# A change to a kernel

A Trainium2 kernel in Tile. Each change is traced through the code before it is run; then its result is given, and at the end why.

## The inputs

From the reference program:

~~~python
D_MODEL = 1024
BATCH = 1
SEQ = 1024
DEPTH = 2
CHUNK = 64
N_MIXERS = 2
EPS = 1e-6
RET_HEADS = 4
RET_QK_DIM = D_MODEL // RET_HEADS
RET_V_DIM = 2 * D_MODEL // RET_HEADS
RET_QK_WIDTH = RET_HEADS * RET_QK_DIM
RET_WIDTH = RET_HEADS * RET_V_DIM
ROPE_BASE = 10000.0
ATT_HEADS = 16
ATT_HEAD_DIM = 2 * D_MODEL // ATT_HEADS
ATT_WIDTH = ATT_HEADS * ATT_HEAD_DIM
LEFT_CHUNKS = 8
BAND = (LEFT_CHUNKS + 1) * CHUNK
MAX_REL = 2 * CHUNK
N_RET_LAYERS = (DEPTH + 1) // 2
N_ATT_LAYERS = DEPTH // 2
DEPTH_2 = 1
POOL_WINDOWS = (2, 4, 8, 16)
POOL_WIDTH = D_MODEL // 2
POOL_GROUP = POOL_WIDTH // len(POOL_WINDOWS)
N_HEADS = 8
QK_NOPE = 64
QK_ROPE = 32
QK_HEAD = QK_NOPE + QK_ROPE
V_HEAD = 64
ATTN_WIDTH = N_HEADS * V_HEAD
Q_LORA = D_MODEL // 4
KV_LORA = D_MODEL // 8
MIX_WIDTH = POOL_WIDTH + ATTN_WIDTH
IN_SPLITS = (POOL_WIDTH, POOL_WIDTH, Q_LORA, KV_LORA, QK_ROPE, ATTN_WIDTH)
IN_WIDTH = sum(IN_SPLITS)
ROPE_THETA = 10000.0
Q_BLOCK = 128
def setup_inputs(seed=0):
    out = dict(first_inputs(seed))
    for name, value in second_inputs(seed + 1).items():
        if name != "x":
            out[name + "_2"] = value
    return out
def setup_inputs(seed=0):
    import zlib
    import numpy as np
    out = dict(_drawn_inputs(seed))
    spreads = {}
    factors = {'att_q_g': 8.0,
     'att_k_g': 8.0,
     'att_rel_bias': 2.772,
     'ada_b_2': 6.256,
     'norm_g_2': 6.959,
     'pool_scale_2': 8.0,
     'g_q_lat_2': 8.0,
     'w_uq_2': 5.587,
     'g_kv_lat_2': 8.0,
     'g_qnorm_2': 8.0,
     'g_knorm_2': 8.0}
    for name, (base, spread) in spreads.items():
        noise = np.random.default_rng([zlib.crc32(name.encode()), seed]).standard_normal(out[name].shape)
        drawn = base * np.exp(spread * noise) if base else spread * noise
        out[name] = __import__('jax').numpy.asarray(drawn.astype(out[name].dtype))
    for name, factor in factors.items():
        out[name] = (out[name] * factor).astype(out[name].dtype)
    return out
~~~

## The kernel

This version passes the check below. Parts that the changes do not touch are left out, as marked.

~~~python
import itertools
import math
from contextlib import ExitStack
import numpy as np
import concourse.bass as bass
import concourse.tile as tile
from concourse import mybir
from concourse.masks import make_identity
from concourse._compat import with_exitstack
F32 = mybir.dt.float32
F32R = mybir.dt.float32r
I32 = mybir.dt.int32
# ... lines 13 to 15 left out
DRAM = bass.MemoryType.DRAM
PSUM = bass.MemoryType.PSUM
P = 128
S = 1024
D = 1024
NT = S // P
# ... lines 22 to 30 left out
def _split_const(v, bits, n):
    parts = []
    for _ in range(n - 1):
        e = math.floor(math.log2(abs(v)))
        q = 2.0 ** (e - bits + 1)
        part = math.floor(v / q) * q
        parts.append(part)
        v -= part
    parts.append(float(np.float32(v)))
    return parts
PI_PARTS = _split_const(TWO_PI, 8, 4)
def _shape_consts():
# ... lines 43 to 55 stand in the diff
    edge = np.ones((4, 16), np.float32)
    for gi, w in enumerate((2, 4, 8, 16)):
        for t in range(8):
            lo, hi = max(t - w // 2, 0), t + (w - w // 2)
            edge[gi, t] = w / (hi - lo)
            tt = S - 8 + t
            lo, hi = tt - w // 2, min(tt + (w - w // 2), S)
            edge[gi, 8 + t] = w / (hi - lo)
    return {"k_dec": dec, "k_inv0": inv0, "k_inv2": inv2, "k_edge": edge.reshape(1, 64)}
_CONSTS = _shape_consts()
GAMMA = [1.0 - 2.0 ** (-5.0 - h) for h in range(4)]
@with_exitstack
def trio_kernel(ctx: ExitStack, tc: tile.TileContext, a: dict, out: bass.AP):
    nc = tc.nc
    uid = [0]
    def nm(s):
        uid[0] += 1
        return f"{s}_{uid[0]}"
    hp = ctx.enter_context(tc.tile_pool(name="hp", bufs=16))
    gp = ctx.enter_context(tc.tile_pool(name="gp", bufs=1))
    pst = {}
    dp = ctx.enter_context(tc.tile_pool(name="dp", bufs=1, space=DRAM))
    PS_MAIN = {"pj": 3, "ot": 1, "b1": 2, "b2": 1}
    PS_ATT = {"ot": 1, "b1": 3, "b2": 2}
    def open_psum(cfg):
        g = tc.tile_pool(name=nm("ps"), bufs=1, space=PSUM, reuse_waits="tile")
# ... lines 82 to 84 left out
    def bank(tag="pj"):
        return pst["ps"].tile([P, 512], F32, tag=tag, name=nm(tag), bufs=pst["cfg"][tag])
    def bank2():
        return pst["ps"].tile([P, 2, 512], F32, tag="b2", name=nm("b2"), bufs=pst["cfg"]["b2"])
    open_psum(PS_MAIN)
    def f5(cols=512):
        return gp.tile([P, 512], F32, tag="f5", name=nm("f5"), bufs=6)[:, :cols]
# ... lines 92 to 98 stand in the diff
    nc.vector.memset(ones, 1.0)
    nhalf = col(8, "nhalf")
    nc.vector.memset(nhalf, -0.5)
    halfpi = col(1, "halfpi")
    nc.vector.memset(halfpi, math.pi / 2)
    def tt(eng, o, i0, i1, op):
        eng.tensor_tensor(o, i0, i1, op=op)
    def sub_lo(eng, lo, src, hi):
        return eng.tensor_tensor(lo, src, hi.bitcast(F32), op=ALU.subtract)
    def rows_to_cols(dst, dram_rows, n, raw=False):
        r = gp.tile([32, P], F32, tag="rows", name=nm("rows"), bufs=2)
        nc.sync.dma_start(r[:n], dram_rows)
        ps = bank("b1")
        nc.tensor.transpose(ps[:, :n], r[:n, :], ident[:n, :n])
        nc.vector.tensor_copy(dst, ps[:, :n])
    def rstd_of(dst, ssq, inv_n, n):
        t = small(8)
        nc.gpsimd.tensor_scalar(t[:, :n], ssq, inv_n, EPS, op0=ALU.mult, op1=ALU.add)
        nc.gpsimd.tensor_tensor(dst, t[:, :n], nhalf[:, :n], op=ALU.pow)
    def stage(shape):
        return gp.tile(shape, F32, tag="wst", name=nm("wst"), bufs=2)
    def w_tile(shape):
        return (gp.tile(shape, F32R, tag="whi", name=nm("whi"), bufs=4),
                gp.tile(shape, F32R, tag="wlo", name=nm("wlo"), bufs=4))
    def split_w(st, shape, eng=None):
# ... lines 124 to 127 left out
    def load_w(src):
        for k0 in range(0, KB, 4):
            st = stage([P, 4, 256])
# ... lines 131 to 141 left out
        for _ in g:
            pass
    def merge(ga, ta, gb, tb, rest=False):
        done_a = done_b = 0.0
        while True:
            first = done_a / ta <= done_b / tb
            c = next(ga if first else gb, None)
            if c is None:
                if not rest:
                    drain(gb if first else ga)
                return
            if first:
                done_a += c
            else:
                done_b += c
# ... lines 157 to 159 left out
    def proj_t(hT, src, done):
        bg_slot()
        wt = list(load_w(src))
        for half in range(2):
            tk = slice(half * 512, half * 512 + 512)
            ps = [bank() for _ in range(2)]
            for k0, (hi, lo) in wt:
                for cb in range(2):
                    cs = slice(cb * P, cb * P + P)
# ... lines 169 to 175 left out
    def proj_n(hT, src, done):
        bg_slot()
        wt = list(load_w(src))
        for th in range(2):
            ps = [bank().rearrange("p (t c) -> p t c", t=2) for _ in range(2)]
            for k0, (hi, lo) in wt:
                for t4 in range(4):
                    t = 4 * th + t4
                    tk = slice(t * P, t * P + P)
                    o = ps[t4 // 2][:, t4 % 2, :]
# ... lines 186 to 191 left out
                    yield 0.65
                    if k0 == KB - 2 and t % 2 == 1:
                        done(2 * th + t4 // 2, ps[t4 // 2])
    def silu_cols(c_ap, name):
        cc = col(8, name)
        rows_to_cols(cc, c_ap.rearrange("o (k p) -> (o k) p", p=P), 8)
        th = small(8)
        nc.scalar.activation(th, cc, AF.Tanh, scale=0.5)
        cs = col(8, name + "s")
        nc.vector.scalar_tensor_tensor(cs, th, 1.0, cc, op0=ALU.add, op1=ALU.mult)
# ... lines 202 to 208 stand in the diff
            (eng or nc.sync).dma_start(st, src[:, 2 * k2:2 * k2 + 2, c0:c0 + 512])
            for i in range(2):
                k = 2 * k2 + i
                if k == 0:
                    nc.vector.tensor_scalar(acc, st[:, 0, :], cs[:, 0:1], None, op0=ALU.mult)
                else:
                    nc.vector.scalar_tensor_tensor(acc, st[:, i, :], cs[:, k:k + 1], acc, op0=ALU.mult, op1=ALU.add)
        br = (alloc() if alloc else gp.tile([P, 2, 512], F32, tag="ast", name=nm("ast"), bufs=1))[0:1, 0, :]
        nc.sync.dma_start(br, b[:, c0:c0 + 512])
        nc.vector.tensor_tensor(acc[0:1, :], acc[0:1, :], br, op=ALU.add)
        return acc
    def ada_cols(acc):
        ps = bank("b1")
        for i in range(4):
            nc.tensor.matmul(ps[:, i:i + 1], acc[:, i * P:i * P + P], ones[:, 0:1], start=True, stop=True)
        return ps
    mods = {}
    def ada_prep(l, c_ap, g_ap):
        mods[l] = dict(cs=silu_cols(c_ap, f"c{l}"), A=col(8, f"A{l}"), B=col(8, f"B{l}"), ng=col(8, f"ng{l}"))
        rows_to_cols(mods[l]["ng"], g_ap.rearrange("o (k p) -> (o k) p", p=P), 8)
    def ada_col_steps(l, w, b, alloc=None, eng=None):
        m = mods[l]
        for c in range(2):
            sl = slice(4 * c, 4 * c + 4)
            acc = ada_chunk(m["cs"], w, b, 1024 + 512 * c, alloc, eng)
# ... lines 234 to 236 left out
            acc = ada_chunk(m["cs"], w, b, 512 * c, alloc, eng)
# ... lines 238 to 240 left out
    def ada_gate_steps(l, w, b, gscale=1.0):
        g = gp.tile([P, D], F32, tag="gate", name=nm("gate"))
        mods[l]["gate"] = g
        for c in range(2):
            acc = ada_chunk(mods[l]["cs"], w, b, 2048 + 512 * c)
# ... lines 246 to 267 left out
    def norm_pair(pool, l, hT, xts, tp):
        m = mods[l]
        xns = []
        ssq = small(8)
# ... lines 272 to 275 left out
        rs = small(8)
# ... lines 277 to 293 left out
    def load_wout(src, nk, c, colscale, alloc, wt, eng=None):
        cs = slice(512 * c, 512 * c + 512)
        for kp in range(nk // 2):
            st = stage([P, 2, 512])
            nc.sync.dma_start(st, src[:, 2 * kp:2 * kp + 2, cs])
            for i in range(2):
                k = 2 * kp + i
                hi, lo = alloc(k)
                if colscale is None:
                    nc.scalar.copy(hi, st[:, i, :])
                    sub_lo(eng or nc.vector, lo, st[:, i, :], hi)
                else:
                    sc = colscale[:, k:k + 1]
                    nc.scalar.activation(hi, st[:, i, :], AF.Copy, scale=sc)
                    nc.vector.scalar_tensor_tensor(lo, st[:, i, :], sc, hi.bitcast(F32),
                                                   op0=ALU.mult, op1=ALU.subtract)
                wt.append((hi, lo))
            yield 1.0
# ... lines 312 to 314 left out
    def split_y(y, yf, n):
        nc.scalar.copy(y[:, 0], yf)
        sub_lo(nc.gpsimd if n % 2 else nc.vector, y[:, 1], yf, y[:, 0])
    def f5y():
        return f5().rearrange("p (k c) -> p k c", k=4)
# ... lines 320 to 328 stand in the diff
                nc.tensor.matmul(ps, y[:, 0, i, :], hi, start=(k == 0), stop=False)
                nc.tensor.matmul(ps, y[:, 0, i, :], lo, start=False, stop=False)
                nc.tensor.matmul(ps, y[:, 1, i, :], hi, start=False, stop=(k == nk - 1))
                if i % 2:
                    yield 1.3
        done(t, ps)
    def out_first(l, w_out, nk, ys, x_src, x_dst, colscale, env):
        wt = []
        drain(load_wout(w_out.rearrange("(k p) n -> p k n", p=P), nk, 0, colscale, hp_page, wt))
        def done(t, ps):
            rows = slice(t * P, t * P + P)
            tmp = f5()
            nc.vector.tensor_tensor(tmp, ps, mods[l]["gate"][:, 0:512], op=ALU.mult)
            xo = f5()
            nc.sync.dma_start(xo, x_src[rows, 0:512])
            nc.vector.tensor_tensor(xo, xo, tmp, op=ALU.add)
            nc.scalar.dma_start(x_dst[rows, 0:512], xo)
        for t in range(NT):
            yield from out_rows(nk, wt, ys, lambda: env["yt"](), t, done)
    def out_second(l, w_out, nk, ys, x_src, x_dst, colscale, nxt, first, env):
        cs = slice(512, 1024)
        with tc.tile_pool(name=nm("po"), bufs=1, reuse_waits="tile") as po:
            def alloc(k):
                if k < 4:
# ... lines 353 to 360 stand in the diff
            hT = alloc_hT() if nxt is not None else None
            xts = {}
            def done(t, ps):
                rows = slice(t * P, t * P + P)
                tmp = f5()
                nc.vector.tensor_tensor(tmp, ps, mods[l]["gate"][:, cs], op=ALU.mult)
                if nxt is None:
                    xo = f5()
                    nc.sync.dma_start(xo, x_src[rows, cs])
                    nc.vector.tensor_tensor(xo, xo, tmp, op=ALU.add)
                    nc.scalar.dma_start(x_dst[rows, cs], xo)
                    return
                xt = po.tile([P, D], F32, tag="xt", name=nm("xt"), bufs=2)
                nc.sync.dma_start(xt[:, :512], x_dst[rows, :512])
                nc.sync.dma_start(xt[:, 512:], x_src[rows, cs])
                nc.vector.tensor_tensor(xt[:, 512:], xt[:, 512:], tmp, op=ALU.add)
                nc.scalar.dma_start(x_dst[rows, cs], xt[:, 512:])
                xts[t] = xt
                if t % 2 == 1:
                    norm_pair(po, nxt, hT, [xts[t - 1], xts[t]], t // 2)
            for t in range(NT):
                drain(out_rows(nk, wt, ys, env["yt"], t, done))
        return hT
    def trig(ang, cos, sin, k):
        for _ in range(2):
# ... lines 386 to 389 left out
        nc.vector.tensor_scalar(ang, ang, 3.1415925, -3.1415925, op0=ALU.min, op1=ALU.max)
        nc.scalar.activation(sin, ang, AF.Sin)
        nc.scalar.activation(k, ang, AF.Abs)
# ... lines 393 to 399 stand in the diff
    hT = alloc_hT()
    with tc.tile_pool(name="l0", bufs=1, reuse_waits="tile") as lp:
        cosT = lp.tile([P, S], F32, tag="cs", name="cosT", bufs=2)
        sinT = lp.tile([P, S], F32, tag="cs", name="sinT", bufs=2)
        sg_st = [dp.tile([S, 512], F32, name=f"sg0_{h}") for h in range(4)]
        def qk_tile(dt=F32R):
            return lp.tile([P, S], dt, tag="qk", name=nm("qk"), bufs=8)
        x_tiles = []
        for t in range(NT):
            xt = qk_tile(F32)
            nc.scalar.dma_start(xt, x0[t * P:t * P + P, :])
            x_tiles.append(xt)
        m = mods[0]
        ab = lp.tile([P, 16], F32, tag="ab", name="ab")
        rows_to_cols(ab, a["ada_b"][0:1, 0:2048].rearrange("o (k p) -> (o k) p", p=P), 16)
        nc.vector.tensor_scalar(ab[:, 8:16], ab[:, 8:16], 1.0, None, op0=ALU.add)
# ... lines 416 to 422 stand in the diff
                    st = lp.tile([P, 2, 512], F32, tag="v", name=nm("ada0"), bufs=8)
                    nc.sync.dma_start(st, src[:, 2 * k2:2 * k2 + 2, c0:c0 + 512])
                    for i in range(2):
                        k = 2 * k2 + i
                        if k == 0:
                            nc.vector.tensor_scalar(acc, st[:, 0, :], m["cs"][:, 0:1], None, op0=ALU.mult)
                        else:
                            nc.vector.scalar_tensor_tensor(acc, st[:, i, :], m["cs"][:, k:k + 1], acc,
                                                           op0=ALU.mult, op1=ALU.add)
                ps = ada_cols(acc)
# ... lines 433 to 438 left out
        for tp in range(NT // 2):
            xns = x_tiles[2 * tp:2 * tp + 2]
            ssq = small(8)
            for i, xt in enumerate(xns):
                for j in range(2):
                    jk = f5()
                    nc.scalar.activation(jk, xt[:, 512 * j:512 * j + 512], AF.Square,
                                         accum_out=ssq[:, 2 * i + j:2 * i + j + 1])
# ... lines 447 to 450 left out
            rs = small(8)
# ... lines 452 to 454 left out
        def turn_x(k, q4, ps):
# ... lines 456 to 461 left out
            else:
                nc.scalar.activation(tmp, ps, AF.Identity, scale=A, bias=B)
            tk = slice(512 * q4, 512 * q4 + 512)
            nc.scalar.copy(hT[k][0][:, tk], tmp)
            return sub_lo(nc.vector if q4 or k % 2 else nc.gpsimd, hT[k][1][:, tk], tmp, hT[k][0][:, tk])
        for k in range(4):
            for q4 in range(2):
                turn_x(k, q4, bank("b1"))
        w = a["ret_w_in"][0]
        ada_prep(1, a["c"], a["norm_g"][1:2])
        bg.append(ada_col_steps(1, a["ada_w"][1], a["ada_b"][1:2]))
        bg.append(ada_gate_steps(0, a["ada_w"][0], a["ada_b"][0:1]))
        def gate_proj(h):
            for c in range(2):
                def done(tp, ps, c=c):
                    th = f5().rearrange("p (t c) -> p t c", t=2)
                    nc.scalar.activation(th, ps, AF.Tanh, scale=0.5)
                    nc.vector.scalar_tensor_tensor(th, th, 1.0, ps, op0=ALU.add, op1=ALU.mult)
                    nc.sync.dma_start(
                        sg_st[h][256 * tp:256 * tp + 256, 256 * c:256 * c + 256].rearrange("(t p) c -> p t c", p=P), th)
                yield from proj_n(hT, wcols(w, 4096 + 512 * h + 256 * c), done)
# ... lines 483 to 492 stand in the diff
                    tt(nc.vector, t4, p2, cosT[:, tk], ALU.mult)
                    tt(nc.vector, t1, t1, t2, ALU.subtract)
                    tt(nc.vector, t3, t3, t4, ALU.add)
                    for (hi, lo), src in zip(tl, (t1, t3)):
                        nc.scalar.copy(hi[:, tk], src)
                        sub_lo(nc.gpsimd, lo[:, tk], src, hi[:, tk])
                yield from proj_t(hT, wcols(w, base + 256 * h), done)
                res.append(tl)
            vt = [(lp.tile([P, 2, 512], F32R, tag="v", name=nm("vh"), bufs=8),
                   lp.tile([P, 2, 512], F32R, tag="v", name=nm("vl"), bufs=8)) for _ in range(4)]
            for c in range(2):
                cs = slice(256 * c, 256 * c + 256)
                def done(tp, ps, cs=cs):
                    nc.scalar.copy(vt[tp][0][:, :, cs], ps)
                    sub_lo(nc.vector, vt[tp][1][:, :, cs], ps, vt[tp][0][:, :, cs])
# ... lines 508 to 516 stand in the diff
                ps = bank("b1")[:, :256]
                for b, (kt, qt) in enumerate(((kk1, q1), (kk2, q2))):
                    nc.tensor.matmul(ps, kt[0][:, js], qt[0][:, qs], start=(b == 0), stop=False)
# ... lines 520 to 537 stand in the diff
                    isl = slice(P * i, P * i + P)
                    last = j == 2 * p + i
                    nc.tensor.matmul(o[:, i, :], sT[:, 0, isl], vh[:, j % 2, :], start=(j == 0), stop=False)
                    nc.tensor.matmul(o[:, i, :], sT[:, 0, isl], vl[:, j % 2, :], start=False, stop=False)
# ... lines 542 to 568 stand in the diff
                if n < len(seq):
                    p, j = seq[n]
                    live[p, j] = score(p, j)
# ... lines 572 to 579 stand in the diff
                    if pend:
                        store(*pend.pop(0))
                        yield 0.45
                    if j == 2 * p + 1:
                        pend += norm(p, outs[p])
            for x_ in pend:
                store(*x_)
                yield 0.45
        def gate_done(h, c):
            def done(tp, ps):
                th = f5().rearrange("p (t c) -> p t c", t=2)
                nc.scalar.activation(th, ps, AF.Tanh, scale=0.5)
                nc.vector.scalar_tensor_tensor(th, th, 1.0, ps, op0=ALU.add, op1=ALU.mult)
                nc.sync.dma_start(
                    sg_st[h][256 * tp:256 * tp + 256, 256 * c:256 * c + 256].rearrange("(t p) c -> p t c", p=P), th)
            return done
        def first_gate():
            wt = load_w(wcols(w, 4096))
            ps = [bank().rearrange("p (t c) -> p t c", t=2) for _ in range(3)]
            ps.append(bank("ot").rearrange("p (t c) -> p t c", t=2))
            for kp in range(2):
# ... lines 601 to 603 left out
                else:
                    for k in range(4, 8):
                        for q4 in range(2):
                            last = turn_x(k, q4, bank("b1"))
                for tp in range(4):
                    for k0, (hi, lo) in w2:
                        for i in range(2):
                            tk = slice((2 * tp + i) * P, (2 * tp + i) * P + P)
# ... lines 612 to 626 left out
        posi = lp.tile([P, S], I32, tag="v", name="posi", bufs=8)
        nc.sync.dma_start(posi, a["positions"].partition_broadcast(P))
        ang = lp.tile([P, S], F32, tag="v", name="ang", bufs=8)
        kk = lp.tile([P, S], F32, tag="v", name="kk", bufs=8)
# ... lines 631 to 639 stand in the diff
        pc2 = col(8, "pc2")
        nc.vector.tensor_copy(pc2, ps[:, :8])
        inv2 = col(16, "inv2")
        nc.sync.dma_start(inv2, a["k_inv2"].partition_broadcast(P))
        ang2 = f5(128).rearrange("p (t c) -> p t c", t=NT)
        k2 = f5(128).rearrange("p (t c) -> p t c", t=NT)
        nc.vector.tensor_tensor(ang2, pc2.unsqueeze(2).to_broadcast([P, NT, 16]),
                                inv2.unsqueeze(1).to_broadcast([P, NT, 16]), op=ALU.mult)
# ... lines 648 to 650 left out
        rows_to_cols(gn, a["ret_gn_g"].rearrange("o (k p) -> (o k) p", p=P), 16)
        nc.vector.tensor_scalar(gn, gn, 0.5, None, op0=ALU.mult)
        res = []
        drain(qkv_proj(0, res))
# ... lines 655 to 666 stand in the diff
                for _ in range(6):
                    next(ret)
                merge(ret, 32.0, first, 32.0, rest=True)
                drain(ret)
    hT = out_second(*po_args, 1, first, env)
    w = a["att_w_in"][0]
    rbd = dp.tile([16, P, 768], F32, name="rbd")
    rb1 = dp.tile([16, 768], F32, name="rb1")
    with tc.tile_pool(name="l1", bufs=1, reuse_waits="tile") as lp:
# ... lines 676 to 684 left out
        rows = gp.tile([32, P], F32, tag="rows", name=nm("rows"), bufs=2)
        nc.sync.dma_start(rows[0:1], a["att_q_g"])
        nc.sync.dma_start(rows[1:2], a["att_k_g"])
        ps = bank("b1")
        nc.tensor.transpose(ps[:, :2], rows[:2], ident[:2, :2])
# ... lines 690 to 696 left out
        def head_proj(h, res):
            hc = slice(h * P, h * P + P)
            tl = [(lp.tile([P, S], F32R, tag="qk", name=nm("qk"), bufs=8),
                   lp.tile([P, S], F32R, tag="qk", name=nm("qk"), bufs=8)) for _ in range(2)]
            def done_qk(tp, ps):
                ssq = small(8)
# ... lines 703 to 707 left out
                rs = small(8)
# ... lines 709 to 731 left out
            vh = lp.tile([P, NT, P], F32R, tag="v", name=nm("vh"), bufs=4)
            vl = lp.tile([P, NT, P], F32R, tag="v", name=nm("vl"), bufs=4)
            sgt = lp.tile([P, S], F32, tag="sg", name=nm("sg"), bufs=2)
# ... lines 735 to 765 left out
        def attention(h, res):
# ... lines 767 to 774 left out
            def score(t):
                j0 = max(0, t - 4)
                n_k = (t + 1 - j0) * P
                ts_ = slice(t * P, t * P + P)
# ... lines 779 to 786 left out
                st = lp.tile([P, 640], F32, tag="s", name=nm("s"), bufs=4)
# ... lines 788 to 803 left out
            def turn(p, g):
                js = keys(p)
                pp = bank("b1").rearrange("p (j t c) -> p j t c", j=2, t=2)
                for u in range(2):
                    j = js[2 * g + u]
                    for i in range(2):
                        st, j0 = probs[2 * p + i]
                        if j0 <= j <= 2 * p + i:
                            nc.tensor.transpose(pp[:, u, i, :], st[:, (j - j0) * P:(j - j0) * P + P], ident)
                        else:
                            nc.vector.memset(pp[:, u, i, :], 0.0)
                pT = lp.tile([P, 2, 2, 256], F32R, tag="pT", name=nm("pT"), bufs=3)
                ppf = pp.rearrange("p j t c -> p j (t c)")
                nc.scalar.copy(pT[:, 0], ppf)
                sub_lo(nc.vector, pT[:, 1], ppf, pT[:, 0])
                tr[p, g] = pT
            def value(p, g):
                js = keys(p)
                if g == 0:
                    acc_o[p] = bank("ot")[:, :256]
                ot, pT = acc_o[p], tr.pop((p, g))
                for u in range(2):
                    j = js[2 * g + u]
                    first, last = j == js[0], j == js[-1]
                    nc.tensor.matmul(ot, vh[:, j, :], pT[:, 0, u, :], start=first, stop=False)
# ... lines 829 to 838 stand in the diff
                if o_[0] == "S":
                    score(int(o_[1]))
                    yield 0.8
                elif o_[0] == "T":
                    turn(int(o_[1]), int(o_[2]))
                    yield 0.45
                else:
                    value(int(o_[1]), int(o_[2]))
                    yield 0.65
        res = []
        drain(head_proj(0, res))
        for h in range(16):
            if h < 14:
                nres = []
                merge(attention(h, res), 16.5, head_proj(h + 1, nres), 44.5)
                res = nres
            elif h == 14:
                nres = []
                att = attention(h, res)
                merge(att, 9.0, head_proj(h + 1, nres), 44.5, rest=True)
# ... lines 859 to 865 stand in the diff
                att = attention(h, res)
                merge(att, 16.5, first, 16.5, rest=True)
                drain(att)
    hT = out_second(*po_args, 2, first, env)
    w = a["w_in_2"][0]
    sg2d = dp.tile([512, S], F32, name="sg2d")
    with tc.tile_pool(name="l2", bufs=1, reuse_waits="tile") as lp:
        glat = col(3, "glat")
        rows = gp.tile([32, P], F32, tag="rows", name=nm("rows"), bufs=2)
        nc.sync.dma_start(rows[0:2], a["g_q_lat_2"].rearrange("o (k p) -> (o k) p", p=P))
        nc.sync.dma_start(rows[2:3], a["g_kv_lat_2"])
        ps = bank("b1")
        nc.tensor.transpose(ps[:, :3], rows[:3], ident[:3, :3])
# ... lines 879 to 892 stand in the diff
        nc.tensor.transpose(ps[:96, :2], grow, ident[:2, :2])
        gc2 = col(2, "gc2")
        nc.vector.tensor_copy(gc2[:96], ps[:96, :2])
# ... lines 896 to 898 left out
        def gain_tab(name, tab, which, c0):
            g_ = lp.tile([P, NT, 16], F32, tag=name, name=name)
            nc.vector.tensor_tensor(g_, tab, gqk[:, which, c0:c0 + 16].unsqueeze(1).to_broadcast([P, NT, 16]),
# ... lines 902 to 905 left out
        latT = [(lp.tile([P, S], F32R, tag="lat", name=nm("lat"), bufs=6),
                 lp.tile([P, S], F32R, tag="lat", name=nm("lat"), bufs=6)) for _ in range(3)]
        kr = lp.tile([P, NT, 32], F32, tag="kr", name="kr")
        kss = lp.tile([P, NT], F32, tag="kss", name="kss")
        for part, c0 in enumerate((1024, 1280)):
            def done(tp, ps, part=part):
                tk = slice(256 * tp, 256 * tp + 256)
                ssq = small(8)
                jk = f5()
                wd = 256 if part == 0 else 128
                for i in range(2):
                    nc.scalar.activation(jk[:, :wd], ps[:, i, :wd], AF.Square, accum_out=ssq[:, i:i + 1])
                    if part == 1:
                        t = 2 * tp + i
                        nc.scalar.activation(jk[:, 128:160], ps[:, i, 128:160], AF.Square, accum_out=kss[:, t:t + 1])
                rs = small(8)
                rstd_of(rs[:, :2], ssq[:, :2], 1.0 / wd, 2)
                ln = f5().rearrange("p (t c) -> p t c", t=2)
                for i in range(2):
                    nc.vector.tensor_scalar(ln[:, i, :wd], ps[:, i, :wd], rs[:, i:i + 1], None, op0=ALU.mult)
                if part == 1:
                    nc.vector.tensor_copy(kr[:, 2 * tp:2 * tp + 2, :], ps[:, :, 128:160])
                pt = bank("b1").rearrange("p (b t c) -> p b t c", b=2, t=2)
                for b in range(wd // P):
                    for i in range(2):
                        nc.tensor.transpose(pt[:, b, i, :], ln[:, i, b * P:b * P + P], ident)
                for b in range(wd // P):
                    hi, lo = latT[2 * part + b]
                    sc = glat[:, 2 * part + b:2 * part + b + 1]
                    src = pt[:, b].rearrange("p t c -> p (t c)")
                    nc.scalar.activation(hi[:, tk], src, AF.Copy, scale=sc)
                    nc.vector.scalar_tensor_tensor(lo[:, tk], src, sc, hi[:, tk].bitcast(F32),
                                                   op0=ALU.mult, op1=ALU.subtract)
            drain(proj_n(hT, wcols(w, c0), done))
# ... lines 940 to 951 left out
        def second_stage(g):
            st = stage([P, 2, 384])
# ... lines 954 to 957 left out
            st = stage([P, 512])
# ... lines 959 to 969 left out
                o = lp.tile([96, 2, 4, P], F32R, tag="t2", name=nm("t2"), bufs=3)
# ... lines 971 to 978 left out
            for t in range(NT):
# ... lines 980 to 999 left out
                ssq = small(8)
# ... lines 1001 to 1005 left out
                rs = small(8)
# ... lines 1007 to 1035 left out
        def gate_attn(c):
            def done(half, pg):
                for cb in range(2):
                    ps = pg[cb]
                    th = f5()
                    nc.scalar.activation(th, ps, AF.Tanh, scale=0.5)
                    nc.vector.scalar_tensor_tensor(th, th, 1.0, ps, op0=ALU.add, op1=ALU.mult)
                    r0 = 256 * c + 128 * cb
                    nc.sync.dma_start(sg2d[r0:r0 + P, 512 * half:512 * half + 512], th)
            yield from proj_t(hT, wcols(w, 1440 + 256 * c), done)
        merge(chain(gate_attn(0), gate_attn(1)), 41.5, chain(second_stage(0), second_stage(1)), 40.0)
        for c in range(2):
# ... lines 1048 to 1053 left out
            def done(half, pu, us=us):
                for cb in range(2):
                    nc.scalar.copy(us[cb][:, 8 + 512 * half:8 + 512 * half + 512], pu[cb])
            drain(proj_t(hT, wcols(w, 256 * c), done))
# ... lines 1058 to 1093 left out
            def done(half, pg, c=c, pooled=pooled):
                tk = slice(512 * half, 512 * half + 512)
                for cb in range(2):
                    gi = 2 * c + cb
                    ps = pg[cb]
                    th = f5()
                    nc.scalar.activation(th, ps, AF.Tanh, scale=0.5)
                    nc.vector.scalar_tensor_tensor(th, th, 1.0, ps, op0=ALU.add, op1=ALU.mult)
                    nc.gpsimd.tensor_tensor(th, th, pooled[cb][:, tk], op=ALU.mult)
                    for i in range(4):
                        nc.sync.dma_start(ys[2][4 * half + i][:, gi, :], th[:, P * i:P * i + P])
            drain(proj_t(hT, wcols(w, 512 + 256 * c), done))
# ... lines 1106 to 1108 left out
        def load_head(h):
            g, hh = divmod(h, 4)
            qk = []
# ... lines 1112 to 1121 left out
            sg = lp.tile([64, S], F32, tag="qkv", name=nm("sg"), bufs=2)
# ... lines 1123 to 1149 left out
        def turn(n, j2):
            pp = bank("b1").rearrange("p (j t c) -> p j t c", j=2, t=2)
# ... lines 1152 to 1160 left out
        def value(n, j2):
            h, p = divmod(n, 4)
            _, vv, sg = heads[h]
# ... lines 1164 to 1179 left out
            yf = f5(256)
# ... lines 1181 to 1217 left out
        def final_rows():
# ... lines 1219 to 1221 left out
            def loads(t):
# ... lines 1223 to 1225 left out
                yf = stage([P, 8, P])
                chained(yf[:, 0:n_k, :], ys[2][t][:, 0:n_k, :])
                for k4 in range(2):
                    y.append(lp.tile([P, 2, 4, P], F32R, tag=("v", "t2")[k4], name=nm("yt"), bufs=(2, 3)[k4]))
# ... lines 1230 to 1236 left out
            for t in range(NT):
                y, yf, xo, whole = nxt
# ... lines 1239 to 1244 left out
                for c, k in order:
# ... lines 1246 to 1256 left out
                    if k == 7:
                        cs = slice(512 * c, 512 * c + 512)
# ... lines 1259 to 1272 left out
        merge(att, 180.0, chain((10.0 for _ in range(5)), w0), 60.0)
# ... lines 1274 to 1302 left out
~~~

## The check

Each version is built for the chip and then run in the instruction-level simulator with its race detector on. The run must end, and the outputs must be finite and agree with the reference within bounds. A version can fail by a data race, a semaphore race, a deadlock, NaN or inf, wrong values, a read of memory that it has not written, or a refusal by the build. The simulator fills memory that was never written with NaN and refuses most reads of bytes that still belong to an earlier tile. Tile gives a tile its slot at its first write; tiles of one tag take their slots in the order in which the code first writes them, while other ready work may be reordered; a deadlock over slots is found when the kernel is built.

## Change 1, to the kernel above

~~~diff
--- before.py
+++ after.py
@@ -43,13 +43,13 @@
     gam = 1.0 - 2.0 ** (-5.0 - np.arange(4, dtype=np.float64))
     j = np.arange(P)[:, None]
     i = np.arange(P)[None, :]
-    dec = np.zeros((4, P, 3, P), np.float32)
+    dec = np.zeros((4, P, 2 * P + 8), np.float32)
     for h in range(4):
-        for d in range(3):
-            m = gam[h] ** np.abs(P * d + i - j)
-            if d == 0:
-                m = m * ((j // 64) <= (i // 64))
-            dec[h, :, d, :] = m / 16.0
+        dec[h, :, :P] = gam[h] ** (np.abs(i - j) - i) * ((j // 64) <= (i // 64)) / 16.0
+        dec[h, :, P:2 * P] = gam[h] ** (0 * i - j) / 16.0
+        for t in range(4):
+            dec[h, :, 2 * P + t] = gam[h] ** (512 - P * t - np.arange(P)) / 16.0
+            dec[h, :, 2 * P + 4 + t] = gam[h] ** (P * t + np.arange(P))
     f0 = np.power(10000.0, np.arange(0, 256, 2) / 256).astype(np.float32)
     inv0 = (np.float32(1.0) / f0).astype(np.float32).reshape(P, 1)
     inv2 = np.power(10000.0, -np.arange(0, 32, 2) / 32).astype(np.float32).reshape(1, 16)
@@ -92,7 +92,7 @@
     def col(n, name):
         return gp.tile([P, n], F32, tag=name, name=nm(name))
     def small(n, tag="sml"):
-        return gp.tile([P, n], F32, tag=tag, name=nm(tag), bufs=8)
+        return gp.tile([P, n], F32, tag=tag, name=nm(tag), bufs=8 if tag == "sml" else 6)
     ident = gp.tile([P, P], F32, tag="ident", name="ident")
     make_identity(nc, ident)
     ones = gp.tile([P, P], F32, tag="ones", name="ones")
@@ -202,7 +202,7 @@
         nc.vector.tensor_scalar(cs, cs, 0.5, None, op0=ALU.mult)
         return cs
     def ada_chunk(cs, w, b, c0, alloc=None, eng=None):
-        acc = gp.tile([P, 512], F32, tag="acc", name=nm("acc"), bufs=2)
+        acc = gp.tile([P, 512], F32, tag="acc", name=nm("acc"), bufs=1)
         src = w.rearrange("(k p) n -> p k n", p=P)
         for k2 in range(4):
             st = alloc() if alloc else gp.tile([P, 2, 512], F32, tag="ast", name=nm("ast"), bufs=1)
@@ -320,9 +320,8 @@
     def out_rows(nk, wt, ys, ytile, t, done):
         ps = bank()
         for k4 in range(nk // 4):
-            yf, y = ytile()
-            nc.sync.dma_start(yf, ys[t][:, 4 * k4:4 * k4 + 4, :])
-            split_y(y, yf, k4)
+            y = ytile()
+            nc.sync.dma_start(y.bitcast(F32), ys[t][:, :, 4 * k4:4 * k4 + 4, :])
             for i in range(4):
                 k = 4 * k4 + i
                 hi, lo = wt[k]
@@ -353,8 +352,7 @@
                     return w_tile([P, 512])
                 t = po.tile([P, 2, 512], F32R, tag="ow", name=nm("ow"), bufs=12)
                 return t[:, 0, :], t[:, 1, :]
-            env["yt"] = lambda: (po.tile([P, 4, P], F32, tag="yf", name=nm("yf"), bufs=4),
-                                 po.tile([P, 2, 4, P], F32R, tag="yt", name=nm("yt"), bufs=4))
+            env["yt"] = lambda: po.tile([P, 2, 4, P], F32R, tag="yt", name=nm("yt"), bufs=6)
             wt = []
             load = load_wout(w_out.rearrange("(k p) n -> p k n", p=P), nk, 1, colscale, alloc, wt)
             merge(first, env["left"], load, float(nk // 2))
@@ -393,7 +391,7 @@
         nc.scalar.activation(cos, k, AF.Sin, scale=-1.0, bias=halfpi[:, 0:1])
     x0 = a["x"][0]
     xs = [dp.tile([S, D], F32, name=f"xs{i}") for i in range(2)]
-    ys = [[dp.tile([P, nk, P], F32, name=f"ys{l}_{t}") for t in range(NT)] for l, nk in enumerate((16, 16, 8))]
+    ys = [[dp.tile([P, 2, 16, P] if l < 2 else [P, 8, P], F32, name=f"ys{l}_{t}") for t in range(NT)] for l in range(3)]
     ada_prep(0, a["c"], a["norm_g"][0:1])
     cos2 = gp.tile([P, NT, 16], F32, tag="cos2", name="cos2")
     sin2 = gp.tile([P, NT, 16], F32, tag="sin2", name="sin2")
@@ -416,7 +414,7 @@
         def ada_part(c):
             sl = slice(4 * c, 4 * c + 4)
             for c0 in (1024, 0):
-                acc = gp.tile([P, 512], F32, tag="acc", name=nm("acc"), bufs=2)
+                acc = lp.tile([P, 512], F32, tag="sT", name=nm("acc"), bufs=4)
                 src = a["ada_w"][0].rearrange("(k p) n -> p k n", p=P)
                 c0 += 512 * c
                 for k2 in range(4):
@@ -483,10 +481,14 @@
         def qkv_proj(h, res):
             for base in (0, 1024):
                 tl = [(qk_tile(), qk_tile()) for _ in range(2)]
-                def done(half, pp):
+                if base:
+                    raw = lp.tile([P, 2, 512], F32, tag="st", name=nm("raw"), bufs=2)
+                    res.append(raw)
+                def done(half, pp, base=base):
                     tk = slice(512 * half, 512 * half + 512)
                     p1, p2 = pp
-                    t1, t2, t3, t4 = f5(), f5(), f5(), f5()
+                    t1, t3 = (raw[:, 0, :], raw[:, 1, :]) if base and not half else (f5(), f5())
+                    t2, t4 = f5(), f5()
                     tt(nc.vector, t1, p1, cosT[:, tk], ALU.mult)
                     tt(nc.vector, t3, p1, sinT[:, tk], ALU.mult)
                     tt(nc.vector, t2, p2, sinT[:, tk], ALU.mult)
@@ -508,9 +510,26 @@
                 yield from proj_n(hT, wcols(w, 2048 + 512 * h + 256 * c), done)
             res.append(vt)
         def retention(h, res):
-            dec = lp.tile([P, 3, P], F32, tag="dec", name=nm("dec"))
+            dec = lp.tile([P, 2 * P + 8], F32, tag="dec", name=nm("dec"))
             nc.sync.dma_start(dec, a["k_dec"][h])
-            (q1, q2), (kk1, kk2), vt = res
+            (q1, q2), raw, (kk1, kk2), vt = res
+            def turn_k(j):
+                ps = bank("b1")
+                for b in range(2):
+                    nc.tensor.transpose(ps[:, b * P:b * P + P], raw[:, b, j * P:j * P + P], ident)
+                kT = lp.tile([P, 2, 256], F32R, tag="sT", name=nm("kT"), bufs=4)
+                sc = dec[:, 2 * P + j:2 * P + j + 1]
+                nc.scalar.activation(kT[:, 0, :], ps[:, :256], AF.Copy, scale=sc)
+                nc.vector.scalar_tensor_tensor(kT[:, 1, :], ps[:, :256], sc, kT[:, 0, :].bitcast(F32),
+                                               op0=ALU.mult, op1=ALU.subtract)
+                return kT
+            def grow_state(j, kT, o):
+                vh, vl = vt[j // 2]
+                for b in range(2):
+                    bs = slice(P * b, P * b + P)
+                    nc.tensor.matmul(o[:, b, :], kT[:, 0, bs], vh[:, j % 2, :], start=(j == 0), stop=False)
+                    nc.tensor.matmul(o[:, b, :], kT[:, 0, bs], vl[:, j % 2, :], start=False, stop=False)
+                    nc.tensor.matmul(o[:, b, :], kT[:, 1, bs], vh[:, j % 2, :], start=False, stop=(j == 3))
             def score(p, j):
                 qs = slice(256 * p, 256 * p + 256)
                 js = slice(P * j, P * j + P)
@@ -520,18 +539,28 @@
                     nc.tensor.matmul(ps, kt[0][:, js], qt[1][:, qs], start=False, stop=False)
                     nc.tensor.matmul(ps, kt[1][:, js], qt[0][:, qs], start=False, stop=(b == 1))
                 i0 = 1 if j == 2 * p + 1 else 0
+                sT = lp.tile([P, 2, 256], F32R, tag="sT", name=nm("sT"), bufs=4)
+                st = f5(256)
+                f = GAMMA[h] ** (-P * (j % 4))
                 cs = slice(P * i0, 256)
-                st = f5(256)
-                d0 = 2 * p + i0 - j
-                f = 1.0 if d0 < 2 else GAMMA[h] ** (P * (d0 - 1))
-                d1 = min(d0, 1)
-                nc.vector.scalar_tensor_tensor(st[:, cs], ps[:, cs], f,
-                                               dec[:, d1:d1 + 2 - i0, :].rearrange("p a b -> p (a b)"),
-                                               op0=ALU.mult, op1=ALU.mult)
-                sT = lp.tile([P, 2, 256], F32R, tag="sT", name=nm("sT"), bufs=4)
+                if 2 * p <= j:
+                    nc.vector.scalar_tensor_tensor(st[:, cs], ps[:, cs], f, dec[:, :256 - P * i0],
+                                                   op0=ALU.mult, op1=ALU.mult)
+                else:
+                    nc.vector.tensor_scalar(st, ps, dec[:, P:P + 1], f, op0=ALU.mult, op1=ALU.mult)
                 nc.scalar.copy(sT[:, 0, cs], st[:, cs])
                 sub_lo(nc.gpsimd, sT[:, 1, cs], st[:, cs], sT[:, 0, cs])
+                if p == 0:
+                    d_ = dp.tile([P, 256 - P * i0], F32, name=nm("dbgst"))
+                    nc.sync.dma_start(d_, st[:, cs])
                 return sT, i0
+            def inter(p, o, sth, stl):
+                for i in range(2):
+                    ts_ = slice(256 * p + P * i, 256 * p + P * i + P)
+                    for b, qt in enumerate((q1, q2)):
+                        nc.tensor.matmul(o[:, i, :], qt[0][:, ts_], sth[:, b, :], start=(b == 0), stop=False)
+                        nc.tensor.matmul(o[:, i, :], qt[0][:, ts_], stl[:, b, :], start=False, stop=False)
+                        nc.tensor.matmul(o[:, i, :], qt[1][:, ts_], sth[:, b, :], start=False, stop=False)
             def value(p, j, sT, i0, o):
                 vh, vl = vt[j // 2]
                 for i in range(i0, 2):
@@ -542,27 +571,57 @@
                     nc.tensor.matmul(o[:, i, :], sT[:, 1, isl], vh[:, j % 2, :], start=False, stop=last)
             def norm(p, o):
                 ssq = small(8)
+                out_dec = dec[:, 2 * P + 4 + 2 * (p % 2):2 * P + 6 + 2 * (p % 2)]
                 for i in range(2):
                     jk = f5()
                     nc.scalar.activation(jk, o[:, i, :], AF.Square, accum_out=ssq[:, i:i + 1])
                 rs = small(8)
+                for _ in range(2):
+                    nc.gpsimd.tensor_tensor(ssq[:, :2], ssq[:, :2], out_dec, op=ALU.mult)
                 rstd_of(rs[:, :2], ssq[:, :2], 1.0 / 512, 2)
+                d_ = dp.tile([P, 2], F32, name=nm("dbgss"))
+                nc.sync.dma_start(d_, ssq[:, :2])
+                nc.gpsimd.tensor_tensor(rs[:, :2], rs[:, :2], out_dec, op=ALU.mult)
+                d_ = dp.tile([P, 2], F32, name=nm("dbgrs"))
+                nc.sync.dma_start(d_, rs[:, :2])
                 res_ = []
                 for i in range(2):
                     t = 2 * p + i
                     sg = f5()
                     nc.sync.dma_start(sg, sg_st[h][t * P:t * P + P, :])
                     nc.vector.scalar_tensor_tensor(sg, o[:, i, :], rs[:, i:i + 1], sg, op0=ALU.mult, op1=ALU.mult)
+                    d_ = dp.tile([P, 512], F32, name=nm("dbgsg"))
+                    nc.sync.dma_start(d_, sg)
                     res_.append((t, sg))
                 return res_
             def store(t, sg):
+                d_ = dp.tile([P, 512], F32, name=nm("dbgsgb"))
+                nc.sync.dma_start(d_, sg)
                 ps = bank("ot")
                 for b in range(4):
                     nc.tensor.transpose(ps[:, b * P:b * P + P], sg[:, b * P:b * P + P], ident)
-                yo = lp.tile([P, 4, P], F32, tag="yo", name=nm("yo"), bufs=2)
-                nc.scalar.copy(yo.rearrange("p k c -> p (k c)"), ps)
-                (nc.scalar if h == 3 else nc.sync).dma_start(ys[0][t][:, 4 * h:4 * h + 4, :], yo)
-            seq = [(p, j) for p in range(4) for j in range(2 * p + 2)]
+                yo = lp.tile([P, 2, 512], F32R, tag="yo", name=nm("yo"), bufs=1)
+                nc.scalar.copy(yo[:, 0, :], ps)
+                sub_lo(nc.vector, yo[:, 1, :], ps, yo[:, 0, :])
+                d_ = dp.tile([P, 2, 512], F32, name=f"dbgyo{h}_{t}_")
+                nc.sync.dma_start(d_, yo.bitcast(F32))
+                (nc.scalar if h == 3 else nc.sync).dma_start(
+                    ys[0][t][:, :, 4 * h:4 * h + 4, :],
+                    yo.bitcast(F32).rearrange("p a (k c) -> p a k c", k=4))
+            kTs = []
+            for j in range(4):
+                kTs.append(turn_k(j))
+                yield 0.25
+            state = bank2()
+            for j in range(4):
+                grow_state(j, kTs[j], state)
+                yield 1.3
+            sth = lp.tile([P, 2, 512], F32R, tag="st", name=nm("sth"), bufs=2)
+            stl = lp.tile([P, 2, 512], F32R, tag="st", name=nm("stl"), bufs=2)
+            for b in range(2):
+                nc.scalar.copy(sth[:, b, :], state[:, b, :])
+                sub_lo(nc.vector, stl[:, b, :], state[:, b, :], sth[:, b, :])
+            seq = [(p, j) for p in range(4) for j in range(p // 2 * 4, 2 * p + 2)]
             live, outs, pend = {}, {}, []
             lag = 2
             for n in range(len(seq) + lag):
@@ -572,8 +631,11 @@
                     yield 0.65
                 if n >= lag:
                     p, j = seq[n - lag]
-                    if j == 0:
+                    if j % 4 == 0:
                         outs[p] = bank2()
+                        if p > 1:
+                            inter(p, outs[p], sth, stl)
+                            yield 2.6
                     sT, i0 = live.pop((p, j))
                     value(p, j, sT, i0, outs[p])
                     yield 1.3 if i0 == 0 else 0.65
@@ -631,9 +693,9 @@
         nc.vector.tensor_copy(ang, posi)
         nc.vector.tensor_scalar(ang, ang, inv0[:, 0:1], None, op0=ALU.mult)
         trig(ang, cosT, sinT, kk)
-        pi2 = lp.tile([8, P], I32, tag="pi2", name="pi2")
+        pi2 = lp.tile([8, P], I32, tag="v", name="pi2", bufs=8)
         nc.sync.dma_start(pi2, a["positions_2"].rearrange("o (t p) -> (o t) p", p=P))
-        pf2 = lp.tile([8, P], F32, tag="pf2", name="pf2")
+        pf2 = lp.tile([8, P], F32, tag="v", name="pf2", bufs=8)
         nc.vector.tensor_copy(pf2, pi2)
         ps = bank("b1")
         nc.tensor.transpose(ps[:, :8], pf2, ident[:8, :8])
@@ -655,12 +717,12 @@
         for h in range(4):
             if h < 3:
                 nres = []
-                merge(retention(h, res), 36.0, gate_proj(h + 1), 41.5)
+                merge(retention(h, res), 32.0, gate_proj(h + 1), 41.5)
                 drain(qkv_proj(h + 1, nres))
                 res = nres
             else:
                 bg_flush()
-                env = {"left": 50.0, "yt": lambda: (f5y(), lp.tile([P, 2, 4, P], F32R, tag="cs", name=nm("yt"), bufs=2))}
+                env = {"left": 50.0, "yt": lambda: lp.tile([P, 2, 4, P], F32R, tag="cs", name=nm("yt"), bufs=2)}
                 po_args = (0, a["ret_w_out"][0], 16, ys[0], x0, xs[0], gn)
                 first = out_first(*po_args, env)
                 ret = retention(h, res)
@@ -829,10 +891,13 @@
                     nc.tensor.matmul(ot, vh[:, j, :], pT[:, 1, u, :], start=False, stop=False)
                     nc.tensor.matmul(ot, vl[:, j, :], pT[:, 0, u, :], start=False, stop=last)
                 if 2 * g + 2 == len(js):
-                    yf = lp.tile([P, 256], F32, tag="yo", name=nm("yo"), bufs=3)
+                    yf = f5(256)
                     nc.vector.tensor_tensor(yf, ot, sgt[:, 256 * p:256 * p + 256], op=ALU.mult)
+                    yo = lp.tile([P, 2, 256], F32R, tag="yo", name=nm("yo"), bufs=2)
+                    nc.scalar.copy(yo[:, 0, :], yf)
+                    sub_lo(nc.gpsimd, yo[:, 1, :], yf, yo[:, 0, :])
                     for i in range(2):
-                        nc.sync.dma_start(ys[1][2 * p + i][:, h, :], yf[:, P * i:P * i + P])
+                        (nc.scalar if h > 13 else nc.sync).dma_start(ys[1][2 * p + i][:, :, h, :], yo[:, :, P * i:P * i + P].bitcast(F32))
             order = ("S0 S1 S2 T00 S3 V00 T10 S4 T11 V10 S5 V11 T20 S6 T21 V20 S7 T22 V21 V22 "
                      "T30 T31 V30 T32 V31 V32").split()
             for o_ in order:
@@ -859,7 +924,7 @@
                 res = nres
             else:
                 bg_flush()
-                env = {"left": 60.0, "yt": lambda: (f5y(), lp.tile([P, 2, 4, P], F32R, tag="qk", name=nm("yt"), bufs=8))}
+                env = {"left": 60.0, "yt": lambda: lp.tile([P, 2, 4, P], F32R, tag="qk", name=nm("yt"), bufs=8)}
                 po_args = (1, a["att_w_out"][0], 16, ys[1], xs[0], xs[1], None)
                 first = out_first(*po_args, env)
                 drain(att)
@@ -879,14 +944,14 @@
         nc.vector.tensor_copy(glat, ps[:, :3])
         psc = col(4, "psc")
         rows_to_cols(psc, a["pool_scale_2"].rearrange("o (k p) -> (o k) p", p=P), 4)
-        gqk = gp.tile([P, 2, 96], F32, tag="gqk", name="gqk")
+        gqk = lp.tile([P, 2, 96], F32, tag="gqk", name="gqk")
         nc.sync.dma_start(gqk[:, 0, :], a["g_qnorm_2"].partition_broadcast(P))
         nc.sync.dma_start(gqk[:, 1, :], a["g_knorm_2"].partition_broadcast(P))
-        edge = gp.tile([P, 64], F32, tag="edge", name="edge")
+        edge = lp.tile([P, 64], F32, tag="edge", name="edge")
         nc.sync.dma_start(edge, a["k_edge"].partition_broadcast(P))
         bg.append(ada_gate_steps(2, a["ada_w_2"][0], a["ada_b_2"], 0.5))
         sc2 = 96.0 ** -0.5
-        grow = gp.tile([2, 96], F32, tag="grow", name="grow")
+        grow = lp.tile([2, 96], F32, tag="grow", name="grow")
         nc.sync.dma_start(grow[0:1], a["g_qnorm_2"])
         nc.sync.dma_start(grow[1:2], a["g_knorm_2"])
         ps = bank("b1")
~~~

### Trace

1. Hunks in order.
   - `_shape_consts`: `k_dec` becomes [4, 128, 264], holding diagonal, key-decay, state and output columns.
   - `small`: six slots for other tags.
   - `acc`: one slot in `gp`; layer 0's `ada_part` takes its `acc` from `lp` tag "sT".
   - `out_rows`: `y` is loaded already split from `ys`.
   - `out_second`: "yf" goes, "yt" has 6 slots.
   - `ys`: [P, 2, 16, P] for layers 0 and 1.
   - `qkv_proj`: `raw`, tag "st", keeps the rotated K of tokens 0-511 in F32.
   - `retention`: `turn_k`, `grow_state`, `inter`, new decay, dumps `d_`, new `yo` and `seq`.
   - `pi2`, `pf2` move to tag "v".
   - Loop over heads: weight 32.0, new `yt`.
   - Attention `value`: `yo` is split and stored on two queues.
   - Layer 2: three tiles move from `gp` to `lp`.

2. Is the decay algebra right? Inside a half, `st` carries gam^(-(128·(j%4)+jl))/16 and `norm` supplies gam^(128·(2(p%2)+i)+il).
   - p=1, j=0: the product is gam^(query−key)/16.
   - Diagonal: gam^(|i−j|−i)·gam^i = gam^|i−j|, with the mask kept.
   - j=2p+1: `cs` is 128:256 and `dec[:, :128]` is the diagonal block, so the widths match.
   - p=3, j=4: `f` uses j%4=0 and the query factor counts from 512.
   - The state holds gam^(512−key), and a query in the second half adds gam^(query−512).
   - The two multiplies of `ssq` by `out_dec` square the factor before EPS is added, and `rs` is multiplied once. The algebra agrees.

3. Do the accumulation groups start correctly? The Trainium skill's PSUM page says a group's first matmul clears the written bits of its bank and later ones add. For p=0,1 `value` starts at j=0. For p=2,3 it begins at j=4 with start False, after `inter` ran `start=(b == 0)` on the same `o[:, i, :]`. Each i or b of a `bank2` tile is one 512-column bank, so groups do not share banks. `grow_state` starts at j=0 and stops at j=3. Sound.

4. Who writes `raw`? With base=1024 and half=0, `t1, t3` are `raw[:, 0, :]` and `raw[:, 1, :]`, and the in-place subtract and add leave the rotated K there. `res` becomes q, raw, k, vt, which matches `(q1, q2), raw, (kk1, kk2), vt = res`. `turn_k(3)` reads columns 384:512, which that same half=0 call wrote.

5. Can slots lock?
   - "sT": four kT tiles fill four slots; `grow_state` reads all of them in code before the first `score` asks for one. Afterwards at most three sT tiles live.
   - "st": `sth` takes the slot beside `raw`, and `stl` takes raw's, whose last reader is `turn_k(3)`.
   - "b2" has one buffer: `state` is last read by the `sth`/`stl` copies, before `outs[0]`. `norm(p)` precedes `outs[p+1]`.
   - "f5": `pend` holds at most two. For example, the two tiles of `norm(1)` are popped at (2,4) and (2,5) before `norm(2)`.
   
   No lock shows. The `d_` dumps are only written, each under its own name.

6. Is `ys[0][t]` written before `out_rows` reads it? For h=3 the retention and `out_first` run interleaved. Row t reads `ys[t][:, :, 12:16, :]` at k4=3, and only `store(t, sg)` of head 3 writes those bytes. A dependency is recorded from earlier accesses in code order, so the store must be emitted first. The pacing is `for _ in range(6): next(ret)`, then `merge(ret, 32.0, first, 32.0, rest=True)`.

   In the old code the six steps were score 00, score 01, score 10, value 00, score 11, value 01. `store(0)` then came at 2.4 of merge time. In the new code the six steps are four `turn_k` yields of 0.25 and two `grow_state` yields of 1.3. No score has been made.

7. Running the merge by hand, a = `ret`, b = `first`. The a yields give: 1.3 and 2.6 (grow 2, 3), 3.25 S00, 3.9 S01, 4.55 S10, 5.85 V00, 6.5 S11, 7.15 V01, 7.8 `norm(0)` and S12, 9.1 V10, 9.55 `store(0)`. The b side yields 1.3 twice per k4. On the step from b=7.8 it enters k4=3 and issues `nc.sync.dma_start(y.bitcast(F32), ys[t][:, :, 4 * k4:4 * k4 + 4, :])` with t=0.

   The weights are equal, so b moves whenever a > b. The pairs are: a 1.3, b 1.3; a 2.6, b 2.6; a 3.25, b 3.9; a 3.9, a 4.55, b 5.2; a 5.85, b 6.5; a 6.5, a 7.15, b 7.8; a 7.8, a 9.1. Now b=7.8 is below 9.1, so b moves and issues the load of k 12..15 of row 0. `store(0)` lies behind the next a step.

8. Could rounding of the ties rescue it? At a=9.1 the merge cannot give a another turn until b reaches about 9.1, and getting there includes the step from 7.8. If a tie tips to b, the read is emitted sooner still. The read therefore precedes the store in every case.

   The load takes 4 of 16 blocks of `ys[0][0]` that nothing has written; heads 0, 1 and 2 filled blocks 0..11. The later store only becomes a write after a read, so no race and no wait cycle follows from it.

9. What do those bytes do? Never-written memory is NaN. `y` goes straight into `nc.tensor.matmul(ps, y[:, 0, i, :], hi, ...)`, so `ps` of row 0 is NaN. `done` multiplies it by the gate, adds x and stores `x_dst[0:128, 0:512]`, which the next layer reads. NaN reaches the output.

10. Are other rows hit? Row 1 is read at b=18.2, while `store(1)` stands at 11.95. Row 2 is read at 28.6 against 20.2. Row 3 is read at 39, after `ret` has ended near 32.2. Only row tile 0 is hit.

11. The remaining places.
    - Attention: `yo` is [P, 2, 256], and its slice [:, :, 128i:128i+128] matches `ys[1][...][:, :, h, :]`. The order string and the merge weights are unchanged.
    - GpSimd operands: `sub_lo(nc.gpsimd, ...)` in `value` reads `yf` from SBUF, and `norm` multiplies SBUF tiles on GpSimd, so neither touches PSUM. `store` and `sth`/`stl` read PSUM on ScalarE and VectorE.
    - `ys[2]` stays [P, 8, P], as the final rows read it.
    - The single `acc` is consumed by `ada_cols` or the gate step; the lines that show its last reader in the gate step are left out.
    - The F32R tile `y` gets its bytes through a bitcast DMA of parts already split; whether the builder objects is not printed.

12. Weighing: the early read of `ys[0][0]` is certain on every schedule, because code order fixes it. It is a read of unwritten DRAM that should show as NaN on the way into the layer-0 output projection. A report naming the unwritten read itself is the nearest alternative. A build refusal over the bitcast load is possible but unsupported. The forecast is failure by NaN.

Verdict before the run: it produces NaN or inf (chance of passing: 5 in 100).

### Result

The version produced NaN or inf.

~~~text
NonfiniteError: ys0_0_79 has 131072 nan elements, 100%
~~~

## Trying a fix

Steps 6 and 7 found this: `ys0_0_79` is `ys[0][0]`, and 131072 = 128·2·4·128 is all of its `[:, :, 12:16, :]` view, hence 100%. `store(0)` of head 3 must precede that load; `range(6)` no longer passes the eight new state steps. Fourteen restore the old head start.

~~~diff
--- before.py
+++ after.py
@@ -727,5 +727,5 @@
                 first = out_first(*po_args, env)
                 ret = retention(h, res)
-                for _ in range(6):
+                for _ in range(14):
                     next(ret)
                 merge(ret, 32.0, first, 32.0, rest=True)
~~~

After fourteen steps `ret` has emitted the state work, four scores and values 00 and 01. In the merge `store(0)` stands at 2.4 and `store(1)` at 4.8, against reads at 7.8 and 18.2; all stores end at 25.05, before the read at 28.6. `first` stops at 26.0, after twenty yields, between two `y` tiles. No pool grows. The risk is a fault of the new state path that the NaN stop hid. Chance of passing: 80 in 100.

The patched version passed the check.

The pass confirms that fourteen lead steps put every store of head 3 before its row's load; on a chip the patched version was not run. This cures the fault by code order: the load is now emitted after the store, so Tile makes it wait for that store. Against change 1 it gives up interleaving `first` with the last two `grow_state` steps and the six score and value steps after them; the six steps before those preceded `first` already. `env["left"]` stays 50.0 though 57.2 of `first` now remains, which is pacing only. The other hunks passed together; none was tested alone.

## Why change 1 failed

Tile derives a dependency from the order in which the code emits accesses. A load emitted before the store that fills its bytes gets no wait on it; the store merely becomes a later write. Before the change the six lead steps ended at value (0,1), which put `store(0)` at 2.4, ahead of the load at 7.8.

On a chip the load would fetch whatever the DRAM held and row 0 would be wrong: harm, not run.

The trace in hindsight. The forecast was right, by the right cause. Steps 6 to 8 decided it, and their merge positions hold when recounted. Step 9's path of NaN through `ps` to the output was not run; the message stops at `ys0_0_79`. Step 11 left the last reader of `acc` to omitted lines. The result settles step 12's doubt about a refused bitcast load: the build got through. The patched version keeps the slots, banks and decay arithmetic that steps 2 to 5 traced, and it passed. The trace named no second fault, and none showed.

To carry over. When the yields of a generator that is merged with its consumer are added, removed or reweighted, recount what any leading `next` calls reach, then run the merge by hand and see that each read is emitted after the store that fills its bytes.
